# A change to a kernel

A Trainium2 kernel in raw Bass. Each change is traced through the code before it is run; then its result is given, and at the end why.

## The inputs

From the reference program:

~~~python
D_MODEL = 1024
BATCH = 1
SEQ = 256
DEPTH = 2
A_QK_DIM = 64
A_V_DIM = 2 * A_QK_DIM
A_WIDTH = D_MODEL // 2
A_HEADS = A_WIDTH // A_V_DIM
Q_BLOCK = 128
ROPE_THETA = 10000.0
POOL_WINDOWS = (2, 4, 8, 16)
B_WIDTH = D_MODEL // 2
POOL_GROUP = B_WIDTH // len(POOL_WINDOWS)
AB_IN = 3 * A_WIDTH + B_WIDTH
C_DIM = 128
C_HEADS = D_MODEL // C_DIM
C_IN = 4 * D_MODEL
CHUNK = 64
D_FF = ((8 * D_MODEL // 3 + 255) // 256) * 256
ALPHA = (2 * DEPTH) ** 0.25
BETA = (8 * DEPTH) ** -0.25
LN_EPS = 1e-5
N_AB = (DEPTH + 1) // 2
N_C = DEPTH // 2
kernel_name = "diffattn_pool_hgrn2_macaron_deepnorm"
_drawn_inputs = setup_inputs
def setup_inputs(seed: int = 0) -> dict:
    key = jax.random.key(seed)
    ks = jax.random.split(key, 20)
    def n(k, shape, s):
        return jax.random.normal(k, shape, jnp.float32) * s
    x = n(ks[0], (BATCH, SEQ, D_MODEL), 1.0)
    offsets = jax.random.randint(ks[1], (BATCH, 1), 0, 4096, dtype=jnp.int32)
    positions = offsets + jnp.arange(SEQ, dtype=jnp.int32)[None, :]
    return {
        "x": x,
        "positions": positions,
        "ln_gain": 1.0 + n(ks[2], (DEPTH, 3, D_MODEL), 0.05),
        "ln_bias": n(ks[3], (DEPTH, 3, D_MODEL), 0.02),
        "ffn1_w_in": n(ks[4], (DEPTH, D_MODEL, 2 * D_FF), D_MODEL ** -0.5),
        "ffn1_w_out": n(ks[5], (DEPTH, D_FF, D_MODEL), BETA * D_FF ** -0.5),
        "ffn2_w_in": n(ks[6], (DEPTH, D_MODEL, 2 * D_FF), D_MODEL ** -0.5),
        "ffn2_w_out": n(ks[7], (DEPTH, D_FF, D_MODEL), BETA * D_FF ** -0.5),
        "ab_w_in": n(ks[8], (N_AB, D_MODEL, AB_IN), D_MODEL ** -0.5),
        "ab_w_o": n(ks[9], (N_AB, A_WIDTH + B_WIDTH, D_MODEL), BETA * (A_WIDTH + B_WIDTH) ** -0.5),
        "diff_lambda": n(ks[10], (N_AB, 4, A_QK_DIM), 0.1),
        "diff_subln": 1.0 + n(ks[11], (N_AB, A_V_DIM), 0.05),
        "pool_w": n(ks[12], (N_AB, len(POOL_WINDOWS), POOL_GROUP, POOL_GROUP), POOL_GROUP ** -0.5),
        "pool_scale": 1.0 + n(ks[13], (N_AB, B_WIDTH), 0.1),
        "c_w_in": n(ks[14], (N_C, D_MODEL, C_IN), D_MODEL ** -0.5),
        "c_w_o": n(ks[15], (N_C, D_MODEL, D_MODEL), BETA * D_MODEL ** -0.5),
        "c_norm": 1.0 + n(ks[16], (N_C, C_DIM), 0.05),
        "hgrn_gamma": n(ks[17], (DEPTH, D_MODEL), 0.1),
    }
def setup_inputs(seed=0):
    import zlib
    import numpy as np
    out = dict(_drawn_inputs(seed))
    spreads = {}
    factors = {'diff_subln': 5.021, 'pool_scale': 2.676, 'c_norm': 5.266, 'hgrn_gamma': 8.0}
    for name, (base, spread) in spreads.items():
        noise = np.random.default_rng([zlib.crc32(name.encode()), seed]).standard_normal(out[name].shape)
        drawn = base * np.exp(spread * noise) if base else spread * noise
        out[name] = __import__('jax').numpy.asarray(drawn.astype(out[name].dtype))
    for name, factor in factors.items():
        out[name] = (out[name] * factor).astype(out[name].dtype)
    return out
~~~

## The kernel

This version passes the check below. Parts that the changes do not touch are left out, as marked.

~~~python
from contextlib import ExitStack
import concourse.bass as bass
from concourse import mybir
ALU = mybir.AluOpType
ACT = mybir.ActivationFunctionType
AX = mybir.AxisListType
F32 = mybir.dt.float32
F32R = mybir.dt.float32r
I32 = mybir.dt.int32
U8 = mybir.dt.uint8
P = 128
D = 1024
SEQ = 256
TT = SEQ // P
KB = D // P
D_FF = 2816
FC = 256
NC = D_FF // FC
# ... lines 19 to 28 stand in the diff
POOLS = (2, 4, 8, 16)
UNIT = 2048
RAW = 3
RING = 6
# ... lines 33 to 39 left out
ALPHA = (2 * DEPTH) ** 0.25
LN_EPS = 1e-5
LAMBDA_INIT = 0.2
SM_SCALE = 64 ** -0.5
# ... lines 44 to 53 left out
ORDER = ("F0", "AB", "F1", "F2", "C", "F3")
def build(nc, x, positions, ln_gain, ln_bias, ffn1_w_in, ffn1_w_out, ffn2_w_in, ffn2_w_out, ab_w_in, ab_w_o,
          diff_lambda, diff_subln, pool_w, pool_scale, c_w_in, c_w_o, c_norm, hgrn_gamma, consts, out):
    with ExitStack() as ctx:
        def sb(name, shape, dt=F32):
            return ctx.enter_context(nc.sbuf_tensor(name, shape, dt))
        def sem(name):
            return ctx.enter_context(nc.semaphore(name))
        raw = sb("raw", [P, RAW, UNIT])
        w_hi = sb("w_hi", [P, RING, UNIT], F32R)
        w_lo = sb("w_lo", [P, RING, UNIT], F32R)
        x_tok = sb("x_tok", [P, TT, D])
# ... lines 66 to 69 left out
        ffn_tok = sb("ffn_tok", [P, 2, TT, FC])
        ln_gb = sb("ln_gb", [P, 2, D])
        arena = sb("arena", [P, 8704])
# ... lines 73 to 94 left out
        G = bank[4:6]
        T = bank[6:8]
        PROD = [bank[5], bank[3], bank[2], bank[1], bank[0], bank[6], bank[7]]
        hT_hi_flat, hT_lo_flat = (a[:].rearrange("p a f -> p (a f)") for a in (hT_hi, hT_lo))
        PLAIN, SUMS = RING - 2, RING - 1
# ... lines 100 to 108 left out
        silu_ready, hid_ready, hidT_done, hidT_hi, hidT_lo = (
            sem("silu_ready"), sem("hid_ready"), sem("hidT_done"), sem("hidT_hi_ready"), sem("hidT_lo_ready"))
        hidT_copied, hid_step1, hid_step2, hid_sums = (
            sem("hidT_copied"), sem("hid_step1"), sem("hid_step2"), sem("hid_sums"))
        plain_hi, plain_lo, plain_used = sem("plain_hi"), sem("plain_lo"), sem("plain_used")
        w_step1, w_step2, w_sums = sem("w_step1"), sem("w_step2"), sem("w_sums")
# ... lines 115 to 121 stand in the diff
        y_done, var_ready, rstd_ready, x_ready = sem("y_done"), sem("var_ready"), sem("rstd_ready"), sem("x_ready")
        xT_done, xT_hi_ready, xT_lo_ready = sem("xT_done"), sem("xT_hi_ready"), sem("xT_lo_ready")
        dve_step, act_step, pool_step = sem("dve_step"), sem("act_step"), sem("pool_step")
        out_stored = sem("out_stored")
        S = {n: sem(n) for n in (
            "ab_tables_landed", "pool_tables_landed", "angles_ready", "sincos_ready", "lambda_products", "lambda_exps",
            "rope_done", "u_ready", "v_ready", "qkT_done", "qkT_ready",
            "scores_done", "maxima_ready", "probs_ready", "weights_ready", "weightsT_done", "weightsT_ready", "o_done",
            "eps_ready", "o_squares", "o_rms", "o_ready", "oT_done", "oT_hi", "oT_lo",
            "dT_done", "dT_ready", "poolT_done", "poolT_hi", "poolT_lo",
# ... lines 132 to 137 left out
        FFN_UNITS = 3 * NC
# ... lines 139 to 142 left out
        C_COLUMN = {"v": 4, "gate": 6}
# ... lines 144 to 152 left out
        FFN = {"F0": (0, ffn1_w_in, ffn1_w_out), "F1": (0, ffn2_w_in, ffn2_w_out),
               "F2": (1, ffn1_w_in, ffn1_w_out), "F3": (1, ffn2_w_in, ffn2_w_out)}
        NORMS = {"F0": (0, 0.5 / ALPHA), "AB": (1, 1.0 / ALPHA), "F1": (2, 0.5 / ALPHA),
                 "F2": (3, 0.5 / ALPHA), "C": (4, 1.0 / ALPHA), "F3": (5, 0.5 / ALPHA)}
        SILUS = {"F0": 0, "F1": 1, "F2": 2, "F3": 3}
        BEFORE_C = "F2" if "C" in ORDER else None
        BEFORE_AB = "F0" if "AB" in ORDER else None
# ... lines 160 to 163 left out
        MIX_SLOTS = {"AB": (2, 3, 0, 1, 4, 5) * 2, "C": (2, 3, 0, 1, 4, 5) * 2 + (2, 3, 0, 1, 2, 3, 4, 5)}
        FIRST_PAIR = {"F0": 0, "F1": 1, "F2": 0, "F3": 0}
        slot_of, nth, free_by = [], [], []
# ... lines 167 to 205 left out
        block = ctx.enter_context(nc.Block())
        def region(a, *shape):
            n = 1
            for s in shape:
                n *= s
            v = arena[:, a:a + n]
            if len(shape) == 2:
                v = v.rearrange("p (a b) -> p a b", a=shape[0])
            if len(shape) == 3:
                v = v.rearrange("p (a b c) -> p a b c", a=shape[0], b=shape[1])
            return v
# ... lines 217 to 254 left out
        gate = [region(1536, TT, 512), region(0, TT, 512)]
# ... lines 256 to 271 left out
        EXP_ENDS = EXP[0][:, 1, 0]
        EXP_TOTALS = (EXP[0][:, 1, 1, 0, P // 2 - 1:P // 2], EXP_ENDS[:, 1, 0:1])
        EXP_USED = [psum[:, 4:6].rearrange("p b f -> p (b f)")[:, P:], psum[:, 6:8].rearrange("p b f -> p (b f)")]
# ... lines 275 to 283 stand in the diff
        kept_both = region(0, 512)
        SUM_PLACES = {name: region(1536 if name == BEFORE_AB else 3584, 4, 512) for name in FFN}
        def exponent(n, t):
# ... lines 287 to 292 left out
        def _(sp):
            def raw_free(n, i=None):
                last = nth[n - RAW]
# ... lines 296 to 302 left out
            def load_halves(n_static, i, w, kh, parts, g0, c):
                raw_free(n_static, i)
                dst = raw[:, n_static % RAW].rearrange("p (k g f) -> p k g f", k=4, g=2)
# ... lines 306 to 383 left out
        def _(act):
            steps = [0]
            def step(ins):
                steps[0] += 1
                ins.then_inc(act_step, 1)
                act.wait_ge(act_step, steps[0])
# ... lines 390 to 395 left out
            def split_hi(n):
                if n >= N_UNITS:
                    return
                landed(n)
                freed(free_by[n])
                nc.scalar.copy(w_hi[:, slot_of[n]], raw[:, n % RAW]).then_inc(hi_ready, 1)
            def split_plain_hi(n):
                landed(n)
                freed(plain_free[nth[n] - 1])
                nc.scalar.copy(w_hi[:, PLAIN, 0:1536], raw[:, n % RAW, 512:]).then_inc(plain_hi, 1)
            def split_sums_hi(name, n):
                act.wait_ge(w_sums, nth[n])
                freed(sums_free[nth[n] - 1])
                nc.scalar.copy(w_hi[:, SUMS], SUM_PLACES[name].rearrange("p a f -> p (a f)")).then_inc(sums_hi, 1)
# ... lines 410 to 425 left out
            def ffn_silu(name, t, c, g):
                act.wait_ge(chunk_done[t], STD_CHUNK[c] + CHUNKS_BEFORE[name] + 1)
                nc.scalar.activation(ffn_tok[:, 0, t], g[:, 0:FC], ACT.Silu).then_inc(silu_ready, 1)
            def hidT_copy(name, c, src):
                f = SILUS[name]
                act.wait_ge(hidT_done, N_T * f + c + 1)
                if f or c:
                    act.wait_ge(hidT_lo, NH * f + c)
                if c:
                    act.wait_ge(late_lo, N_PROD * f + c)
                nc.scalar.copy(hid_places, src.rearrange("p (j t f) -> p j t f", j=2, t=TT)).then_inc(hidT_copied, 1)
            def hid_early_hi(name, c):
                f = SILUS[name]
                act.wait_ge(hid_sums, N_PROD * f + c + 1)
                if f or c:
                    act.wait_ge(early_used, (N_PROD - 1) * f + c)
                nc.scalar.copy(hT_hi_flat[:, EARLY], hid_blocks[:, EARLY_HID]).then_inc(hidT_hi, 1)
            def hid_late_hi(name, c):
                f = SILUS[name]
                if f or c:
                    act.wait_ge(sums_used, N_PROD * f + c)
                nc.scalar.copy(hT_hi_flat[:, LATE], hid_blocks[:, LATE_HID]).then_inc(late_hi, 1)
            def up_copy(name, c, b):
# ... lines 449 to 461 stand in the diff
                if m == 0:
                    ffn_silu(name, 0, 0, G[0])
                    ffn_silu(name, 1, 0, G[1])
# ... lines 465 to 475 left out
                else:
# ... lines 477 to 491 left out
                    hid_late_hi(name, 0)
                    act.wait_ge(hid_ready, hid + 3)
                    ffn_silu(name, 1, 1, G[1])
# ... lines 495 to 527 stand in the diff
                        nc.scalar.activation(kept[0], PROD[0], ACT.Copy, scale=NORMS[name][1]).then_inc(copied_out, 1)
                        split_hi(n + 3)
# ... lines 530 to 541 stand in the diff
                split_hi(n + 1)
                for t in range(TT):
                    ffn_silu(name, t, c, G[t])
# ... lines 545 to 550 left out
            def mix_ab(m):
# ... lines 552 to 566 left out
                for i in range(4):
                    act.wait_ge(S["qkT_done"], i + 1)
                    nc.scalar.activation((qT, kT)[i // 2][:, :, (i % 2) * P:(i % 2 + 1) * P],
                                         bank[i].rearrange("p (h f) -> p h f", h=4), ACT.Copy,
                                         scale=(SM_SCALE, 1.0)[i // 2]).then_inc(S["qkT_ready"], 1)
# ... lines 572 to 821 left out
        def _(dve):
            steps = [0]
            def step(ins):
                steps[0] += 1
                ins.then_inc(dve_step, 1)
                dve.wait_ge(dve_step, steps[0])
            def split_lo(n):
                if n >= N_UNITS:
                    return
                dve.wait_ge(hi_ready, nth[n])
                nc.vector.tensor_tensor(w_lo[:, slot_of[n]], raw[:, n % RAW], w_hi[:, slot_of[n]].bitcast(F32),
                                        ALU.subtract).then_inc(lo_ready, 1)
            def split_plain_lo(n):
                dve.wait_ge(plain_hi, nth[n])
                nc.vector.tensor_tensor(w_lo[:, PLAIN, 0:1536], raw[:, n % RAW, 512:],
                                        w_hi[:, PLAIN, 0:1536].bitcast(F32), ALU.subtract).then_inc(plain_lo, 1)
# ... lines 838 to 853 stand in the diff
                dve.wait_ge(sums_hi, nth[n])
                if halves:
                    for h, signal in enumerate((sums_half, sums_lo)):
                        cs = slice(h * D, (h + 1) * D)
                        nc.vector.tensor_tensor(w_lo[:, SUMS, cs],
                                                SUM_PLACES[name].rearrange("p a f -> p (a f)")[:, cs],
                                                w_hi[:, SUMS, cs].bitcast(F32), ALU.subtract).then_inc(signal, 1)
                    return
                nc.vector.tensor_tensor(w_lo[:, SUMS], SUM_PLACES[name].rearrange("p a f -> p (a f)"),
                                        w_hi[:, SUMS].bitcast(F32), ALU.subtract).then_inc(sums_lo, 1)
            def hidden_sums(name, c):
                f = SILUS[name]
                a = hid_blocks.rearrange("p (a f) -> p a f", f=P)
                a21, a22, s3, a11, a12, s1, s2, s4 = (a[:, b] for b in range(8))
# ... lines 868 to 874 stand in the diff
                nc.vector.tensor_tensor(s2, s1, a11, ALU.subtract).then_inc(hid_step2, 1)
                dve.wait_ge(hid_step2, N_PROD * f + c + 1)
                nc.vector.tensor_tensor(s4, a12, s2, ALU.subtract).then_inc(hid_sums, 1)
            def hid_early_lo(name, c):
                dve.wait_ge(hidT_hi, NH * SILUS[name] + c + 1)
                nc.vector.tensor_tensor(hT_lo_flat[:, EARLY], hid_blocks[:, EARLY_HID], hT_hi_flat[:, EARLY].bitcast(F32),
                                        ALU.subtract).then_inc(hidT_lo, 1)
            def hid_late_lo(name, c):
# ... lines 883 to 907 stand in the diff
                else:
                    dve.wait_ge(piece_hi, (PIECES - 1) * n + k + 1)
                cs = slice(k * 512, (k + 1) * 512)
# ... lines 911 to 916 left out
            def first_xT_split(t, h, k0=0):
                dve.wait_ge(xT_hi_ready, 2 * h + t + 1)
                dst = (slice(None), slice(4 * h + k0, 4 * h + 4), slice(t * P, (t + 1) * P))
                nc.vector.tensor_tensor(xT_lo[dst], T[t].rearrange("p (k f) -> p k f", k=4)[:, k0:],
                                        xT_hi[dst].bitcast(F32), ALU.subtract).then_inc(xT_lo_ready, 1)
            def xT_split(m, t):
                for h in range(2):
                    dve.wait_ge(xT_hi_ready, 4 * m + 2 * t + h + 1)
                    dst = (slice(None), slice(4 * h, 4 * h + 4), slice(t * P, (t + 1) * P))
                    nc.vector.tensor_tensor(xT_lo[dst], T[h].rearrange("p (k f) -> p k f", k=4),
                                            xT_hi[dst].bitcast(F32), ALU.subtract).then_inc(xT_lo_ready, 1)
# ... lines 928 to 933 stand in the diff
                    step(nc.vector.scalar_tensor_tensor(out=xs, in0=y[t][h], scalar=factor, in1=xs,
                                                        op0=ALU.mult, op1=ALU.add))
                    step(nc.vector.bn_stats(stats[:, t, h], xs))
# ... lines 937 to 963 left out
            def ffn_hidden(name, t, g, nth, hid):
                dve.wait_ge(silu_ready, 2 * SILUS[name] * len(STD_CHUNK) + nth + 1)
                nc.vector.tensor_tensor(hid, g[:, FC:2 * FC], ffn_tok[:, 0, t], ALU.mult).then_inc(hid_ready, 1)
            def ffn(name, m):
# ... lines 968 to 981 left out
                else:
# ... lines 983 to 987 left out
                    weight_sums(name, s0 + 4, 0)
                    weight_sums(name, s0 + 4, 1)
                    ffn_hidden(name, 0, G[1], 1, ffn_tok[:, 0, 0])
# ... lines 991 to 996 stand in the diff
                    ffn_hidden(name, 1, G[1], 3, ffn_tok[:, 0, 1])
                split_lo(s0 + 5)
# ... lines 999 to 1075 stand in the diff
                split_lo(n + 3)
            def beside(name, c):
# ... lines 1078 to 1097 stand in the diff
                nc.vector.scalar_tensor_tensor(out=kept_both, in0=PROD[6], scalar=factor, in1=kept[1],
                                               op0=ALU.mult, op1=ALU.add).then_inc(moved_out, 1)
            def last_hidT(name, t):
                dve.wait_ge(hidT_hi, NC + t + SILUS[name] * NH)
                nc.vector.tensor_tensor(tile_half(hT_lo[:, 1], t), tile_half(T[0], t),
                                        tile_half(hT_hi[:, 1], t).bitcast(F32), ALU.subtract).then_inc(hidT_lo, 1)
            def rope_tables(part):
# ... lines 1105 to 1120 left out
                if part == 2:
# ... lines 1122 to 1124 left out
                    for a in range(2):
                        ins = nc.vector.tensor_tensor_reduce(out=ang[:, 2], in0=lamv[:, 2 * a], in1=lamv[:, 2 * a + 1],
                                                             scale=1.0, scalar=0.0, op0=ALU.mult, op1=ALU.add,
# ... lines 1128 to 1231 left out
            def layer_c_tables():
                dve.wait_ge(S["c_tables_landed"], 32)
                nc.vector.tensor_copy(decay[:].rearrange("p t b n f -> p (t b n f)").rearrange("p (a f) -> p a f", f=P),
                                      stage)
# ... lines 1236 to 1481 left out
        def _(pool):
            steps = [0]
            def step(ins):
                steps[0] += 1
                ins.then_inc(pool_step, 1)
                pool.wait_ge(pool_step, steps[0])
# ... lines 1488 to 1490 left out
            def load_gb(n):
                l, j = divmod(n, 3)
                for a, src in enumerate((ln_gain, ln_bias)):
                    pool.dma_start(ln_gb[:, a], src[l, j:j + 1].to_broadcast([P, D])).then_inc(gb_landed, 16)
            def norm(n):
                for t in range(TT):
# ... lines 1497 to 1509 stand in the diff
                pool.dma_start(pos_i[:], positions[0].rearrange("(t p) -> p t", p=P)
                               ).then_inc(S["ab_tables_landed"], 16)
                pool.dma_start(invf, consts[:, C_INVF:C_INVF + 32]).then_inc(S["ab_tables_landed"], 16)
                pool.dma_start(lamv.rearrange("p a b -> p (a b)"),
                               diff_lambda.rearrange("n a b -> n (a b)").to_broadcast([P, 256])
                               ).then_inc(S["ab_tables_landed"], 16)
                pool.dma_start(cols[:, 0:1], diff_subln.rearrange("n p -> p n")).then_inc(S["ab_tables_landed"], 16)
# ... lines 1517 to 1523 stand in the diff
            load_gb(0)
            for n, name in enumerate(ORDER):
# ... lines 1526 to 1534 left out
                if name == "C":
                    for hd in range(8):
                        pool.wait_ge(S["head_squares"], 2 * hd + 2)
                        cs = slice(2 * (hd % 2), 2 * (hd % 2) + 2)
                        step(nc.gpsimd.tensor_scalar(ssq[:, 0, cs], ssq[:, 0, cs], 1.0 / P, LN_EPS,
                                                     ALU.mult, ALU.add))
                        nc.gpsimd.tensor_tensor(ssq[:, 1, cs], ssq[:, 0, cs], mhalf[:, 0:2], ALU.pow
# ... lines 1542 to 1548 stand in the diff
                    for l in range(2):
                        pool.dma_start(gam[:, l], hgrn_gamma[l:l + 1].to_broadcast([P, D])
# ... lines 1551 to 1557 left out
        def _(pe):
# ... lines 1559 to 1666 left out
            def rows(n, t, a_hi, a_lo, first, last, free, y, ks, hs, fresh, rest):
# ... lines 1668 to 1670 left out
                for places in order:
                    work = []
                    for k, h in places:
                        cs = slice(k * D + h * 512, k * D + (h + 1) * 512)
# ... lines 1675 to 1693 left out
            B_OF = ((PLAIN, 0), (PLAIN, 2), (PLAIN, 1), (SUMS, 3), (SUMS, 0), (SUMS, 1), (SUMS, 2))
            ALONE = (0, 4, 5, 6)
            def products(name, n, i, c, which, used=None, first=False, last=False, half=False):
# ... lines 1697 to 1699 left out
                for p in which:
                    slot, part = B_OF[p]
# ... lines 1702 to 1709 stand in the diff
                    pe.wait_ge(sums_half, 1)
# ... lines 1711 to 1717 stand in the diff
            def hidden_T(name, readings, dst, tiles=(0, 1)):
                pe.wait_ge(hid_ready, 2 * SILUS[name] * len(STD_CHUNK) + readings[-1][0] + 1)
                for t, (_, src) in zip(tiles, readings):
                    for j in range(2):
                        ins = nc.tensor.transpose(dst[:, j * SEQ + t * P:j * SEQ + (t + 1) * P],
                                                  src[:, j * P:(j + 1) * P], ident[:])
# ... lines 1724 to 1730 stand in the diff
                    pe.wait_ge(up_copied, before)
                for kh in range(2):
                    pe.wait_ge(hi_ready, nth[n + kh])
# ... lines 1734 to 1738 left out
                for kh in range(2):
                    pe.wait_ge(lo_ready, nth[n + kh])
                    for k in range(4):
                        at = k * 512 + g * FC + j * P
# ... lines 1743 to 1840 stand in the diff
                token_rest(last, 3, 6).then_inc(sums_used, 1)
            def ffn(name, m):
                s0, f = phases[name], SILUS[name]
                hid = 2 * f * len(STD_CHUNK)
# ... lines 1845 to 1853 left out
                else:
# ... lines 1855 to 1860 left out
                    project(s0 + 2, None, 1, G[1], FIRST[2:])
                    project(s0 + 2, None, 1, G[1], SECOND)
                products(name, s0 + 4, None, 0, (1, 2), None, True)
# ... lines 1864 to 1874 stand in the diff
                pe.wait_ge(copied_out, 2 * f + 1)
                project(a, None, 1, G[1], FIRST)
# ... lines 1877 to 1888 stand in the diff
                    xT(m + 1, 0)
                down(name, a + 3, c, 1, 1, False, True, hs=(1,))
            def mix_ab(m):
# ... lines 1892 to 2244 left out
~~~

## The check

Each version is built for the chip and then run in the instruction-level simulator with its race detector on. The run must end, and the outputs must be finite and agree with the reference within bounds. A version can fail by a data race, a semaphore race, a deadlock, NaN or inf, wrong values, a read of memory that it has not written, or a refusal by the build. The simulator fills memory that was never written with NaN and refuses most reads of bytes that still belong to an earlier tile. The race detector takes semaphore waits and drains, with what follows from them, as order. Queue order serves between TensorE's matmuls and transposes, except in the row-tile case below; on another engine it does not order a compute instruction's write after an earlier compute instruction's read, whatever the distance. It also counts as data races, when nothing orders them, two engines on one PSUM bank and 32-partition quadrant, reads included; two matmuls from different row tiles of one tiling mode into one bank and quadrant; and two Pool instructions in which different Q7 cores both read or both write the same 16 partitions, the cores being counted from each operand's start partition. A wait on an engine's compute instruction covers its earlier compute instructions. Most reads of SBUF or PSUM bytes last written under another tensor's name are refused, padding included.

## Change 1, to the kernel above

~~~diff
--- before.py
+++ after.py
@@ -19,10 +19,10 @@
 NPAIR = (NC - 3) // 2
 NH = NC + 1
 N_PROD = NC - 2
-N_COPY = 3
-FIRST_FM = 3
+N_COPY = 2
+FIRST_FM = 2
 N_FM = NC - 1 - FIRST_FM
-STD_CHUNK = {0: 0, 1: 1, 2: 2, NC - 1: 3}
+STD_CHUNK = {0: 0, 1: 1, NC - 1: 2}
 N_T = N_COPY + 2
 N_STD = 2 * NC + 2
 HEADS_A = 4
@@ -115,7 +115,8 @@
         sums_hi, sums_lo, sums_used = sem("sums_hi"), sem("sums_lo"), sem("sums_used")
         sums_half = sem("sums_half")
         up_done, up_copied = sem("up_done"), sem("up_copied")
-        halves_added = [sem(f"halves_added{b}") for b in range(4)]
+        gate_added = [sem(f"gate_added{j}") for j in range(2)]
+        up_added, x_added = sem("up_added"), [sem(f"x_added{i}") for i in range(5)]
         gate_silu, hid_product = sem("gate_silu"), sem("hid_product")
         early_used, late_hi, late_lo = sem("early_used"), sem("late_hi"), sem("late_lo")
         pairs_done, copied_out, moved_out = sem("pairs_done"), sem("copied_out"), sem("moved_out")
@@ -275,9 +276,9 @@
         decay_sums = (hT_hi, hT_lo)
         hid_blocks = region(0, 1024)
         hid_places = bass.AP(hid_blocks.tensor, hid_blocks.offset, [hid_blocks.ap[0], (P, 2), (3 * P, 2), (1, P)])
-        first_halves = ffn_tok[:].rearrange("p a t f -> p (a t f)").rearrange("p (b f) -> p b f", b=2)
-        HALVES = {name: [first_halves[:, 0], first_halves[:, 1], region(5376 if name == BEFORE_AB else 6656, 512),
-                         region(8192 if name == BEFORE_AB else 7168, 512)] for name in FFN}
+        GATES = ffn_tok[:].rearrange("p a t f -> p (a t f)").rearrange("p (b f) -> p b f", b=2)
+        UPS = {name: bass.AP(arena[:].tensor, arena[:].offset + (5376 if name == BEFORE_AB else 6656),
+                             [arena[:].ap[0], (8192 - 5376 if name == BEFORE_AB else 512, 2), (1, 512)]) for name in FFN}
         EARLY, LATE = slice(2 * P, 7 * P), slice(0, 2 * P)
         EARLY_HID, LATE_HID = slice(3 * P, 8 * P), slice(P, 3 * P)
         kept = [region(1024, 512), region(512, 512)]
@@ -449,13 +450,12 @@
                 f = SILUS[name]
                 act.wait_ge(up_done, 4 * (N_FM * f + c - FIRST_FM) + b + 1)
                 if c > FIRST_FM:
-                    act.wait_ge(hid_product, 2 * (N_FM * f + c - FIRST_FM - 1) + b // 2 + 1)
-                dst = HALVES[name][b]
-                nc.scalar.copy(dst, G[0]).then_inc(up_copied, 1)
-            def up_silu(name, c, j):
-                act.wait_ge(halves_added[2 * j], 16 * (N_FM * SILUS[name] + c - FIRST_FM + 1))
-                gate = HALVES[name][2 * j][:, 0:SEQ]
-                nc.scalar.activation(gate, gate, ACT.Silu).then_inc(gate_silu, 1)
+                    act.wait_ge(hid_product, N_FM * f + c - FIRST_FM)
+                nc.scalar.copy((UPS[name] if b // 2 else GATES)[:, b % 2], G[0]).then_inc(up_copied, 1)
+            def gates_silu(name, c):
+                for j in range(2):
+                    act.wait_ge(gate_added[j], 16 * (N_FM * SILUS[name] + c - FIRST_FM + 1))
+                nc.scalar.activation(GATES[:, :, 0:SEQ], GATES[:, :, 0:SEQ], ACT.Silu).then_inc(gate_silu, 1)
             def ffn(name, m):
                 s0, f = phases[name], SILUS[name]
                 hid = 2 * f * len(STD_CHUNK)
@@ -495,33 +495,16 @@
                 split_hi(s0 + 6)
                 hidT_copy(name, 1, G[0])
                 split_plain_hi(s0 + 7)
-                n = s0 + 3 * 2 + 1
-                hid_early_hi(name, 1)
-                hid_late_hi(name, 1)
-                if m:
-                    split_hi(n + 1)
-                ffn_silu(name, 0, 2, G[0])
-                if m == 0:
-                    split_hi(n + 1)
-                split_sums_hi(name, n)
-                split_hi(n + 2)
-                ffn_silu(name, 1, 2, G[0])
-                split_plain_hi(n + 3)
-                hidT_copy(name, 2, G[0])
                 last = NC - 2
                 for c in range(FIRST_FM, NC - 1):
                     n = s0 + 3 * c + 1
                     split_hi(n + 1)
-                    if c == FIRST_FM:
-                        hid_early_hi(name, c - 1)
+                    hid_early_hi(name, c - 1)
                     up_copy(name, c, 0)
                     split_hi(n + 2)
-                    if c > FIRST_FM:
-                        hid_early_hi(name, c - 1)
                     hid_late_hi(name, c - 1)
                     up_copy(name, c, 1)
                     split_sums_hi(name, n)
-                    up_silu(name, c, 0)
                     up_copy(name, c, 2)
                     if c == last:
                         act.wait_ge(plain_used, N_PROD * (f + 1))
@@ -530,12 +513,12 @@
                     else:
                         split_plain_hi(n + 3)
                     up_copy(name, c, 3)
-                    up_silu(name, c, 1)
+                    gates_silu(name, c)
                 n, c = s0 + FFN_UNITS - 1, NC - 1
                 act.wait_ge(pairs_done, f + 1)
-                nc.scalar.activation(SUM_PLACES[name][:, 0], PROD[4], ACT.Copy, scale=NORMS[name][1]
+                nc.scalar.activation(SUM_PLACES[name][:, 0], PROD[4], ACT.Copy, scale=-NORMS[name][1]
                                      ).then_inc(copied_out, 1)
-                act.wait_ge(hid_product, 2 * N_FM * (f + 1))
+                act.wait_ge(hid_product, N_FM * (f + 1))
                 act.wait_ge(sums_used, N_PROD * (f + 1))
                 nc.scalar.copy(hT_hi[:, 0], hid_blocks[:, 0:512]).then_inc(hidT_hi, 1)
                 split_hi(n)
@@ -838,16 +821,16 @@
             def weight_sums(name, n, part):
                 w = raw[:, n % RAW].rearrange("p (a f) -> p a f", a=4)
                 b12, b11, b22, b21 = (w[:, a] for a in range(4))
-                t1, t2, t3, t4 = (SUM_PLACES[name][:, a] for a in range(4))
+                t1, t2, _, t4 = (SUM_PLACES[name][:, a] for a in range(4))
                 if part == 0:
                     dve.wait_ge(raw_landed[n % RAW], 32 * (n // RAW))
                     if nth[n] > 1:
                         dve.wait_ge(sums_lo, nth[n] - 1)
-                    nc.vector.tensor_tensor(t1, b12, b11, ALU.subtract).then_inc(w_step1, 1)
-                    nc.vector.tensor_tensor(t3, b22, b12, ALU.subtract)
+                    nc.vector.tensor_tensor(SUM_PLACES[name][:, 0:3:2], w[:, 1:3], b12.unsqueeze(1).to_broadcast([P, 2, 512]),
+                                            ALU.subtract).then_inc(w_step1, 1)
                 else:
                     dve.wait_ge(w_step1, nth[n])
-                    nc.vector.tensor_tensor(t2, b22, t1, ALU.subtract).then_inc(w_step2, 1)
+                    nc.vector.tensor_tensor(t2, b22, t1, ALU.add).then_inc(w_step2, 1)
                     dve.wait_ge(w_step2, nth[n])
                     nc.vector.tensor_tensor(t4, b21, t2, ALU.subtract).then_inc(w_sums, 1)
             def split_sums_lo(name, n, halves=False):
@@ -868,7 +851,7 @@
                 if c < FIRST_FM:
                     dve.wait_ge(hidT_copied, N_COPY * f + c + 1)
                 else:
-                    dve.wait_ge(hid_product, 2 * (N_FM * f + c - FIRST_FM + 1))
+                    dve.wait_ge(hid_product, N_FM * f + c - FIRST_FM + 1)
                 nc.vector.tensor_tensor(s1, a21, a22, ALU.add).then_inc(hid_step1, 1)
                 nc.vector.tensor_tensor(s3, a11, a21, ALU.subtract)
                 dve.wait_ge(hid_step1, N_PROD * f + c + 1)
@@ -883,25 +866,21 @@
                 dve.wait_ge(late_hi, N_PROD * SILUS[name] + c + 1)
                 nc.vector.tensor_tensor(hT_lo_flat[:, LATE], hid_blocks[:, LATE_HID], hT_hi_flat[:, LATE].bitcast(F32),
                                         ALU.subtract).then_inc(late_lo, 1)
-            def last_up_add(name, c):
+            def up_add(name, c):
                 f = SILUS[name]
-                both = HALVES[name][3]
+                ups = UPS[name]
                 dve.wait_ge(up_copied, 4 * (N_FM * f + c - FIRST_FM + 1))
-                nc.vector.tensor_tensor(both[:, 0:SEQ], both[:, 0:SEQ], both[:, SEQ:], ALU.add
-                                        ).then_inc(halves_added[3], 1)
-            def up_product(name, c, j):
+                nc.vector.tensor_tensor(ups[:, :, 0:SEQ], ups[:, :, 0:SEQ], ups[:, :, SEQ:], ALU.add
+                                        ).then_inc(up_added, 1)
+            def up_product(name, c):
                 f = SILUS[name]
-                gate, up = (HALVES[name][2 * j + g][:, 0:SEQ].rearrange("p (t f) -> p t f", t=TT) for g in range(2))
-                if c == NC - 2:
-                    dst = hid_blocks[:, j * SEQ:(j + 1) * SEQ].rearrange("p (t f) -> p t f", t=TT)
-                else:
-                    dst = hid_places[:, j]
-                if j == 0:
-                    dve.wait_ge(hidT_lo, NH * f + c)
-                    dve.wait_ge(late_lo, N_PROD * f + c)
-                dve.wait_ge(gate_silu, 2 * (N_FM * f + c - FIRST_FM) + j + 1)
-                dve.wait_ge(halves_added[2 * j + 1], (1 if j else 16) * (N_FM * f + c - FIRST_FM + 1))
-                nc.vector.tensor_tensor(dst, up, gate, ALU.mult).then_inc(hid_product, 1)
+                gates, ups = (a[:, :, 0:SEQ].rearrange("p j (t f) -> p j t f", t=TT) for a in (GATES, UPS[name]))
+                dst = hid_places if c < NC - 2 else hid_blocks[:, 0:512].rearrange("p (j t f) -> p j t f", j=2, t=TT)
+                dve.wait_ge(hidT_lo, NH * f + c)
+                dve.wait_ge(late_lo, N_PROD * f + c)
+                dve.wait_ge(gate_silu, N_FM * f + c - FIRST_FM + 1)
+                dve.wait_ge(up_added, N_FM * f + c - FIRST_FM + 1)
+                nc.vector.tensor_tensor(dst, ups, gates, ALU.mult).then_inc(hid_product, 1)
             def split_lo_piece(n, k):
                 if k == PIECES - 1:
                     dve.wait_ge(hi_ready, n + 1)
@@ -928,6 +907,9 @@
             def norm_stats(name, t):
                 n, factor = NORMS[name]
                 y = Y if name in FFN else Y_MIX[name]
+                if name in FFN:
+                    for i in ((2, 4), (0, 1, 3))[t]:
+                        dve.wait_ge(x_added[i], 16 * (SILUS[name] + 1))
                 for h in range(2):
                     dve.wait_ge(y_done, 4 * n + 2 * t + h + 1)
                     xs = x_tok[:, t, h * 512:(h + 1) * 512]
@@ -991,6 +973,8 @@
                     split_plain_lo(s0 + 4)
                     split_sums_lo(name, s0 + 4)
                     ffn_hidden(name, 1, G[0], 2, ffn_tok[:, 1, 1])
+                    if name == "F1" and BEFORE_C:
+                        layer_c_tables()
                     hidden_sums(name, 0)
                     hid_early_lo(name, 0)
                     hid_late_lo(name, 0)
@@ -999,77 +983,39 @@
                 split_lo(s0 + 6)
                 hidden_sums(name, 1)
                 split_plain_lo(s0 + 7)
-                n = s0 + 3 * 2 + 1
-                hid_early_lo(name, 1)
-                hid_late_lo(name, 1)
-                weight_sums(name, n, 0)
-                if m == 0:
-                    ffn_hidden(name, 0, G[0], 4, ffn_tok[:, 1, 0])
-                weight_sums(name, n, 1)
-                beside(name, 2)
-                if m:
-                    ffn_hidden(name, 0, G[0], 4, ffn_tok[:, 1, 0])
-                split_lo(n + 1)
-                split_sums_lo(name, n)
-                if m == 0:
-                    ffn_hidden(name, 1, G[0], 5, ffn_tok[:, 1, 1])
-                split_lo(n + 2)
-                if m:
-                    ffn_hidden(name, 1, G[0], 5, ffn_tok[:, 1, 1])
-                split_plain_lo(n + 3)
                 last = NC - 2
                 for c in range(FIRST_FM, NC - 1):
                     n = s0 + 3 * c + 1
-                    if c == FIRST_FM:
+                    if c > FIRST_FM:
+                        up_add(name, c - 1)
+                        up_product(name, c - 1)
                         hidden_sums(name, c - 1)
-                        weight_sums(name, n, 0)
-                        weight_sums(name, n, 1)
-                        hid_early_lo(name, c - 1)
-                        hid_late_lo(name, c - 1)
-                        split_lo(n + 1)
-                    else:
-                        last_up_add(name, c - 1)
-                        weight_sums(name, n, 0)
-                        up_product(name, c - 1, 1)
-                        hidden_sums(name, c - 1)
-                        weight_sums(name, n, 1)
-                        split_lo(n + 1)
-                        hid_early_lo(name, c - 1)
-                        hid_late_lo(name, c - 1)
+                    weight_sums(name, n, 0)
+                    weight_sums(name, n, 1)
+                    hid_early_lo(name, c - 1)
+                    split_lo(n + 1)
+                    hid_late_lo(name, c - 1)
                     beside(name, c)
                     split_lo(n + 2)
                     split_sums_lo(name, n)
-                    up_product(name, c, 0)
-                    if c == last:
-                        dve.wait_ge(copied_out, 2 * f + 1)
-                        add_to_x(1, slice(512, D), kept[0])
-                    else:
+                    if c < last:
                         split_plain_lo(n + 3)
-                last_up_add(name, last)
-                up_product(name, last, 1)
+                split_lo(n + 3)
+                up_add(name, last)
+                up_product(name, last)
                 n, c = s0 + FFN_UNITS - 1, NC - 1
-                split_lo(n - 1)
-                dve.wait_ge(copied_out, 2 * f + 2)
-                first = add_to_x(1, slice(0, 512), SUM_PLACES[name][:, 0])
-                second = add_to_x(0, slice(0, 512), SUM_PLACES[name][:, 0])
                 dve.wait_ge(hidT_hi, NH * f + c)
                 nc.vector.tensor_tensor(hT_lo[:, 0], hid_blocks[:, 0:512], hT_hi[:, 0].bitcast(F32), ALU.subtract
                                         ).then_inc(hidT_lo, 1)
                 sums_out(name)
                 split_lo(n)
-                dve.wait_ge(moved_out, 2 * f + 2)
-                dve.wait_ge(dve_step, first)
-                add_to_x(1, slice(0, 512), kept[1])
-                ffn_hidden(name, 0, G[0], 6, ffn_tok[:, 1, 0])
-                dve.wait_ge(dve_step, second)
-                x0 = x_tok[:, 0].rearrange("p (h f) -> p h f", h=2)
-                step(nc.vector.tensor_tensor(x0, x0, kept_both.unsqueeze(1).to_broadcast([P, 2, 512]), ALU.add))
+                ffn_hidden(name, 0, G[0], 4, ffn_tok[:, 1, 0])
                 split_lo(n + 1)
                 last_hidT(name, 0)
                 split_lo(n + 2)
                 norm_stats(name, 0)
                 norm_gain(name, 0, (0,))
-                ffn_hidden(name, 1, G[1], 7, ffn_tok[:, 1, 1])
+                ffn_hidden(name, 1, G[1], 5, ffn_tok[:, 1, 1])
                 norm_gain(name, 0, (1,))
                 last_hidT(name, 1)
                 norm_scale(name, 0)
@@ -1078,20 +1024,17 @@
                 if name == BEFORE_AB and c in (4, 5, 6):
                     rope_tables(c - 4)
                 if name == "F1" and BEFORE_C:
-                    if c == 2:
-                        layer_c_tables()
                     if c in (4, 5, 6, 7):
                         lower_bound_args(c - 4)
                 if name == BEFORE_C and c in (3, 4, 5, 6):
                     lower_bound_total(c - 3)
                 if name == BEFORE_C and c in (7, 8, 9):
                     lower_bound(c - 7)
-            def add_to_x(t, cs, part):
-                steps[0] += 1
-                nc.vector.tensor_tensor(x_tok[:, t, cs], x_tok[:, t, cs], part, ALU.add).then_inc(dve_step, 1)
-                return steps[0]
             def sums_out(name):
                 f, factor = SILUS[name], NORMS[name][1]
+                dve.wait_ge(copied_out, 2 * f + 2)
+                dve.wait_ge(sums_used, N_PROD * (f + 1))
+                dve.wait_ge(hidT_lo, NH * f + NC - 1)
                 nc.vector.scalar_tensor_tensor(out=kept[1], in0=PROD[5], scalar=factor, in1=kept[0],
                                                op0=ALU.mult, op1=ALU.add).then_inc(moved_out, 1)
                 dve.wait_ge(moved_out, 2 * f + 1)
@@ -1497,13 +1440,29 @@
                     pool.wait_ge(var_ready, 2 * n + t + 1)
                     nc.gpsimd.tensor_tensor(rstd[:, t:t + 1], veps[:, t:t + 1], mhalf[:, 0:1], ALU.pow
                                             ).then_inc(rstd_ready, 1)
-            def add_halves(name, chunks=range(FIRST_FM, NC - 1)):
+            def add_gates(name, chunks):
                 for c in chunks:
-                    for b in range(3):
-                        block = 4 * (N_FM * SILUS[name] + c - FIRST_FM) + b + 1
-                        pool.wait_ge(up_copied, block)
-                        both = HALVES[name][b]
-                        pool.dma_start(both[:, 0:SEQ], both[:, SEQ:], accum_op=ALU.add).then_inc(halves_added[b], 16)
+                    for j in range(2):
+                        pool.wait_ge(up_copied, 4 * (N_FM * SILUS[name] + c - FIRST_FM) + j + 1)
+                        pool.dma_start(GATES[:, j, 0:SEQ], GATES[:, j, SEQ:], accum_op=ALU.add).then_inc(gate_added[j], 16)
+            def add_to_x(i, t, cs, part):
+                pool.dma_start(x_tok[:, t, cs], part, accum_op=ALU.add).then_inc(x_added[i], 16)
+            def add_sums(name):
+                f = SILUS[name]
+                low, high = slice(0, 512), slice(512, D)
+                pool.wait_ge(copied_out, 2 * f + 1)
+                add_to_x(0, 1, high, kept[0])
+                pool.wait_ge(copied_out, 2 * f + 2)
+                add_to_x(1, 1, low, SUM_PLACES[name][:, 0])
+                add_to_x(2, 0, low, SUM_PLACES[name][:, 0])
+                pool.wait_ge(moved_out, 2 * f + 1)
+                pool.wait_ge(x_added[1], 16 * (f + 1))
+                add_to_x(3, 1, low, kept[1])
+                pool.wait_ge(moved_out, 2 * f + 2)
+                pool.wait_ge(x_added[2], 16 * (f + 1))
+                pool.dma_start(x_tok[:, 0].rearrange("p (h f) -> p h f", h=2),
+                               kept_both.unsqueeze(1).to_broadcast([P, 2, 512]), accum_op=ALU.add
+                               ).then_inc(x_added[4], 16)
             pool.wait_ge(lo_ready, RAW + 1)
             with nc.allow_non_contiguous_dma(reason="a few columns of parameters"):
                 pool.dma_start(causal[:], consts[:, C_CAUSAL:C_CAUSAL + P]).then_inc(S["ab_tables_landed"], 16)
@@ -1517,7 +1476,7 @@
                 pool.dma_start(cols[:, 1:2], c_norm.rearrange("n p -> p n")).then_inc(S["pool_tables_landed"], 16)
                 pool.dma_start(cols[:, 2:6], pool_scale[0].rearrange("(g p) -> p g", p=P)
                                ).then_inc(S["pool_tables_landed"], 16)
-                add_halves("F0", (3, 4))
+                add_gates("F0", (2, 3))
                 pool.dma_start(poolw, pool_w[0].rearrange("g p f -> p g f")).then_inc(S["pool_tables_landed"], 16)
                 pool.dma_start(band, consts[:, C_BAND:C_DECAY].rearrange("p (g f) -> p g f", g=4)
                                ).then_inc(S["pool_tables_landed"], 16)
@@ -1542,7 +1501,8 @@
                                                 ).then_inc(S["head_rms"], 1)
                     load_gb(n)
                 if name in FFN:
-                    add_halves(name, range(5 if name == "F0" else FIRST_FM, NC - 1))
+                    add_gates(name, range(4 if name == "F0" else FIRST_FM, NC - 1))
+                    add_sums(name)
                 norm(n)
                 pool.wait_ge(x_ready, 4 * (n + 1))
                 if name == "AB":
@@ -1702,8 +1662,7 @@
                     ts, cs = slice(A_OF[p] * P, (A_OF[p] + 1) * P), slice(part * 512, (part + 1) * 512)
                     work.append((PROD[p], hT_hi_flat[:, ts], hT_lo_flat[:, ts], w_hi[:, slot, cs], w_lo[:, slot, cs],
                                  first, last and p in ALONE))
-                late = 3 in which
-                pe.wait_ge(late_hi if late else hidT_hi, c + (N_PROD if late else NH) * f + 1)
+                pe.wait_ge(hidT_hi, NH * f + c + 1)
                 pe.wait_ge(plain_hi if plain else sums_hi, count)
                 high_passes(work)
                 if half:
@@ -1711,7 +1670,7 @@
                 else:
                     pe.wait_ge(plain_lo if plain else sums_lo, count)
                 weight_rest_passes(work)
-                pe.wait_ge(late_lo if late else hidT_lo, c + (N_PROD if late else NH) * f + 1)
+                pe.wait_ge(hidT_lo, NH * f + c + 1)
                 ins = token_rest_passes(work, True)
                 if used is not None:
                     ins.then_inc(used, 1)
@@ -1724,7 +1683,7 @@
                 ins.then_inc(hidT_done, 1)
             def up_block(name, n, c, b):
                 before = 4 * (N_FM * SILUS[name] + c - FIRST_FM) + b
-                j, g = divmod(b, 2)
+                g, j = divmod(b, 2)
                 if c == FIRST_FM and b == 0:
                     pe.wait_ge(hidT_copied, N_COPY * (SILUS[name] + 1))
                 else:
@@ -1743,98 +1702,47 @@
                         ins = nc.tensor.matmul(G[0][:, 0:SEQ], w_lo[:, slot_of[n + kh], at:at + P],
                                                xT_hi[:, 4 * kh + k], start=False, stop=kh == 1 and k == 3)
                 ins.then_inc(up_done, 1)
-            def product(p, a, w, stop=False):
+            def product(p, a, w, start=False, stop=False):
                 slot, part = B_OF[p]
                 return nc.tensor.matmul(PROD[p], a[:, A_OF[p] * P:(A_OF[p] + 1) * P],
-                                        w[:, slot, part * 512:(part + 1) * 512], start=False, stop=stop)
-            def high(*which):
+                                        w[:, slot, part * 512:(part + 1) * 512], start=start, stop=stop)
+            def high(*which, start=False):
                 for p in which:
-                    ins = product(p, hT_hi_flat, w_hi)
-                return ins
+                    product(p, hT_hi_flat, w_hi, start)
             def weight_rest(*which):
                 for p in which:
-                    ins = product(p, hT_hi_flat, w_lo)
-                return ins
+                    product(p, hT_hi_flat, w_lo)
             def token_rest(last, *which):
                 for p in which:
-                    ins = product(p, hT_lo_flat, w_hi, last and p in ALONE)
+                    ins = product(p, hT_lo_flat, w_hi, stop=last and p in ALONE)
                 return ins
-            def token_chunk(name, s0, c):
+            def feature_chunk(name, s0, c):
                 f, n = SILUS[name], s0 + 3 * c - 1
-                p, hid, hidden = n + 2, 2 * f * len(STD_CHUNK) + 2 * c, NH * f + c
-                pe.wait_ge(hidT_copied, N_COPY * f + c)
-                project(n, None, 0, G[0])
+                p, last, hidden = n + 2, c == NC - 2, NH * f + c
+                up_block(name, n, c, 0)
+                late_products(name, p - 3, c - 2, c == FIRST_FM)
+                up_block(name, n, c, 1)
                 pe.wait_ge(hidT_hi, hidden)
                 pe.wait_ge(plain_hi, nth[p])
                 high(0, 1, 2)
                 pe.wait_ge(plain_lo, nth[p])
-                weight_rest(0, 1, 2)
-                pe.wait_ge(hid_ready, hid + 1)
-                project(n, None, 1, G[0])
-                pe.wait_ge(hidT_lo, hidden)
-                token_rest(False, 0, 1, 2).then_inc(plain_used, 1)
-                pe.wait_ge(sums_hi, nth[p])
-                high(4, 5)
-                pe.wait_ge(sums_lo, nth[p])
-                weight_rest(4)
-                hidden_T(name, ((c * 2, ffn_tok[:, 1, 0]), (c * 2 + 1, ffn_tok[:, 1, 1])), G[0])
-                weight_rest(5)
-                token_rest(False, 4, 5).then_inc(early_used, 1)
-                pe.wait_ge(late_hi, N_PROD * f + c)
-                high(3, 6)
-            def feature_chunk(name, s0, c):
-                f, n = SILUS[name], s0 + 3 * c - 1
-                p, last, first = n + 2, c == NC - 2, c == FIRST_FM
-                hidden, late = NH * f + c, N_PROD * f + c
-                up_block(name, n, c, 0)
-                if first:
-                    weight_rest(3, 6)
-                    pe.wait_ge(late_lo, late - 1)
-                    token_rest(False, 3, 6).then_inc(sums_used, 1)
-                    pe.wait_ge(hidT_hi, hidden)
-                    pe.wait_ge(plain_hi, nth[p])
-                    high(0)
-                elif c == FIRST_FM + 1:
-                    high(6)
-                    weight_rest(3, 6)
-                    pe.wait_ge(late_lo, late - 1)
-                    token_rest(False, 3, 6).then_inc(sums_used, 1)
-                else:
-                    late_products(name, p - 3, c - 2)
-                up_block(name, n, c, 1)
-                if first:
-                    high(1, 2)
-                else:
-                    pe.wait_ge(hidT_hi, hidden)
-                    pe.wait_ge(plain_hi, nth[p])
-                    high(0, 1, 2)
-                pe.wait_ge(plain_lo, nth[p])
                 weight_rest(0, 1)
-                if first:
-                    weight_rest(2)
                 up_block(name, n, c, 2)
-                if not first:
-                    weight_rest(2)
+                weight_rest(2)
                 pe.wait_ge(hidT_lo, hidden)
                 token_rest(last, 0, 1, 2).then_inc(plain_used, 1)
                 pe.wait_ge(sums_hi, nth[p])
                 high(4)
-                if first:
-                    high(5)
                 up_block(name, n, c, 3)
-                if not first:
-                    high(5)
+                high(5)
                 pe.wait_ge(sums_lo, nth[p])
                 weight_rest(4, 5)
                 token_rest(last, 4, 5).then_inc(pairs_done if last else early_used, 1)
-                if first:
-                    pe.wait_ge(late_hi, late)
-                    high(3)
-            def late_products(name, p, c, last=False):
+            def late_products(name, p, c, first=False, last=False):
                 f = SILUS[name]
                 pe.wait_ge(late_hi, N_PROD * f + c + 1)
                 pe.wait_ge(sums_hi, nth[p])
-                high(3, 6)
+                high(3, 6, start=first)
                 pe.wait_ge(sums_lo, nth[p])
                 weight_rest(3, 6)
                 pe.wait_ge(late_lo, N_PROD * f + c + 1)
@@ -1864,11 +1772,9 @@
                 hidden_T(name, ((2 if m == 0 else 1, ffn_tok[:, 0, 0]), (3, ffn_tok[:, 0, 1])), G[0])
                 products(name, s0 + 4, None, 0, (0,), plain_used, True)
                 products(name, s0 + 4, None, 0, (4, 5), early_used, True, half=m == 0)
-                products(name, s0 + 4, None, 0, (3, 6), sums_used, True)
-                token_chunk(name, s0, 2)
                 for c in range(FIRST_FM, NC - 1):
                     feature_chunk(name, s0, c)
-                late_products(name, s0 + FFN_UNITS - 5, NC - 3, True)
+                late_products(name, s0 + FFN_UNITS - 5, NC - 3, last=True)
                 a, c = s0 + FFN_UNITS - 4, NC - 1
                 pe.wait_ge(up_copied, 4 * N_FM * (f + 1))
                 project(a, None, 0, G[0])
@@ -1877,12 +1783,12 @@
                 pe.wait_ge(copied_out, 2 * f + 2)
                 down(name, a + 2, c - 1, 0, 0, True, False, (0,))
                 pe.wait_ge(moved_out, 2 * f + 1)
-                hidden_T(name, ((6, ffn_tok[:, 1, 0]),), T[0], (0,))
+                hidden_T(name, ((4, ffn_tok[:, 1, 0]),), T[0], (0,))
                 down(name, a + 2, c - 1, 0, 0, False, False, (1,))
                 down(name, a + 3, c, 1, 0, False, True)
                 project(a, None, 1, G[1], SECOND)
                 down(name, a + 2, c - 1, 0, 1, False, False, (0,))
-                hidden_T(name, ((7, ffn_tok[:, 1, 1]),), T[0], (1,))
+                hidden_T(name, ((5, ffn_tok[:, 1, 1]),), T[0], (1,))
                 down(name, a + 2, c - 1, 0, 1, False, False, (1,))
                 down(name, a + 3, c, 1, 1, False, True, hs=(0,))
                 if m + 1 < len(ORDER):
~~~

### Trace

1. The hunks, in order.
   - Constants: `N_COPY` and `FIRST_FM` go from 3 to 2, so `N_FM` = 11-1-2 = 8, `STD_CHUNK` = {0:0, 1:1, 10:2} and `N_T` = 4.
   - Semaphores: four `halves_added` become two `gate_added`, `up_added` and five `x_added`.
   - Buffers: `HALVES` becomes `GATES` (over `ffn_tok`) and `UPS` (arena, same columns).
   - ACT: `up_copy` gets a new destination, one `gates_silu` covers both halves, the chunk 2 token code goes, and `PROD[4]` is scaled by a negative factor.
   - DVE: `weight_sums` changes sign and merges two subtractions, `up_add` and `up_product` are merged, `norm_stats` gets waits, `layer_c_tables` moves, and the adds to x leave.
   - Pool: `add_gates`, and `add_sums` as accumulating DMAs.
   - PE: `products` loses its late case, `divmod` is swapped, `token_chunk` goes, and `late_products` gets a start flag.

2. Do the per-layer counts still add up? `hidT_copied` gets two copies (chunks 0 and 1), matching `N_COPY*(f+1)`. `hidT_done` gets chunks 0 and 1 plus two last tiles, 4 = `N_T`. `hidT_hi` gets early halves 0..8 (9), then `hT_hi[:, 0]`, then two tiles: 12 = `NH`. `sums_used` gets eight late products at chunks 2..9 plus one after the loop: 9 = `N_PROD`. `plain_used` gets 1+8 = 9. `early_used` gets 1 plus chunks 2..8, 8 = `N_PROD-1`, and chunk 9 raises `pairs_done`. Token readings per layer are 0..5, and the last chunk uses 4 and 5 in `ffn_hidden` and in `hidden_T`. All agree.

3. Is the first late product right? At c=2, n = s0+5 and p = s0+7, so `late_products(name, p - 3, c - 2, c == FIRST_FM)` is unit s0+4, hidden chunk 0, start=True. `high(3, 6, start=first)` starts banks 1 and 7, and the two rest passes accumulate. It waits for `late_hi` 1, `sums_hi`, `sums_lo` and `late_lo` 1. At c=9 it is chunk 7, and the call after the loop is chunk 8 at s0+28. Each chunk 0..8 appears once, and no remaining `products` call holds 3 or 6.

4. Could PE, ACT and DVE wait in a circle at c=2? ACT: `split_hi(s0+8)`, `hid_early_hi(1)` (hid_sums 2, early_used 1), `up_copy` 0, `split_hi(s0+9)`, `hid_late_hi(1)`, which waits for `sums_used` 1. PE raises that after block 0, before block 1, with ACT not blocking it. DVE: `hidden_sums(1)`, `weight_sums`, `hid_early_lo`, `split_lo(s0+8)`, `hid_late_lo`, `split_lo(s0+9)`, `split_sums_lo`, each except `weight_sums` after its ACT partner. PE then needs `plain_lo` (already issued) and `sums_hi`, which ACT gives before `up_copy` 2. Middle trip c=5: DVE's `up_add(4)` needs four copies of chunk 4, and PE issued block 3 of it after `sums_hi` only. Last trip c=9: `kept[0]` waits for `plain_used`, raised before block 3, and `up_copy` 3 follows. No cycle shows. The `free_by` construction is left out.

5. Does chunk 2 overwrite token data still in use? `up_copy(2, 0)` writes `GATES[:, 0]`, i.e. `ffn_tok[:, 0]`, which `hidden_T` for chunk 1 reads. `pe.wait_ge(hidT_copied, N_COPY * (SILUS[name] + 1))` precedes block 0, and ACT waits for `up_done`, a later PE instruction. The same wait frees bank 4 from `hidT_copy`.

6. Is the gate path ordered? With `g, j = divmod(b, 2)` blocks 0 and 1 are gates, and `up_copy` sends `b // 2 == 0` to `GATES`. Pool waits for count 4*(8f+c-2)+j+1, then accumulates, and `gate_added[j]` reaches 16 per chunk. A DMA's full 16 means its data has landed, per the Trainium skill's "DMA: Bandwidth & Descriptors". `gates_silu` waits for both. The next chunk's copy waits for `hid_product` = 8f+c-2, and the product itself waited for `gate_silu` and `up_added`. For c=3 that is 1, the product of chunk 2. The last chunk's `ffn_hidden` write into `ffn_tok[:, 1, 0]` follows `silu_ready`, which ACT raises after waiting for all eight products.

7. Are the merged product's operands sound? `hid_places` and both inputs are [P,2,2,128], three free dimensions, which the three 3-D patterns of the vector two-tensor form hold. `hidT_lo` and `late_lo` at c cover all earlier reads of `hid_blocks`. `UPS` spans 5376 and 8192 before AB, else 6656 and 7168: the old columns, inside 8704.

8. UPS is now written one chunk sooner; does `stage` suffer in F1? `layer_c_tables()` is now issued before `hidden_sums(name, 0)`. ACT reaches `up_copy(2, …)` only after `hid_early_hi` has waited for `hid_sums`, a later DVE instruction, so the read of `stage` is finished. The table loads themselves stand in unseen lines; nothing printed makes them depend on F1's progress.

9. Does the new sign survive? The four parts are b12, b11, b22, b21. `w[:, 1:3]` minus b12 into places 0 and 2 gives t1 = b11-b12 (negated) and t3 = b22-b12 (as before). t2 = b22+t1 = b22-b12+b11, as before, so t4 stands. Only (SUMS, 0) is negated, `B_OF[4]`, so only `PROD[4]`, and its sole printed evacuation has `scale=-NORMS[name][1]`. Bank 0 is restarted by `down(… True …)` after `copied_out` 2f+2. The single instruction increments `w_step1`, covering both outputs. The values agree.

10. Do the adds to x race? Add 0 (tile 1, high) follows `copied_out` 2f+1. Adds 1 and 2 follow 2f+2. Add 3 touches add 1's bytes and waits for `x_added[1]` full; add 4 covers tile 0 and waits for `x_added[2]`. Accumulating DMAs on the same bytes need exactly such waits per the same page. Add 4's repeated source is allowed, and its destination names each element once. `norm_stats` waits for (2, 4) on tile 0 and (0, 1, 3) on tile 1, the right sets, at 16*(f+1), one increment per FFN. Accumulation is issued from Pool, as the skill requires.

11. Are the sources written and stable? `kept_both` covers `hid_blocks` 0:512, read by the last hidden split; `sums_out` waits for `hidT_lo` 12f+10, that split's own increment. `kept[1]` lies over the sums blocks, whose reads ended before the product of chunk 9. `sums_used` covers bank 7 and `copied_out` 2f+2 follows `pairs_done` for bank 6. DVE awaits each tile's DMAs before that tile's `x_ready`, hence before the next phase reuses their source columns along the printed chain.

12. Does Pool's queue stall the end? `add_gates` for chunks 4..9, then `add_sums`, then `norm`, match the order in which ACT and DVE produce. In F0, (2, 3) plus `range(4, 10)` makes all eight. DVE's `sums_out` does not wait for Pool. The `poolw` load now follows chunk 3 instead of 4; its place is not printed.

13. Weighing: counts, sign, regions and waits all close on printed lines. The riskiest new access is the chain of accumulating DMAs on `x_tok`, closed by `pool.wait_ge(x_added[1], …)`, `pool.wait_ge(x_added[2], …)` and the `x_added` loop in `norm_stats`. The remaining doubt sits in left-out slot tables and arena places. The forecast is a pass.

Verdict before the run: it passes the check (chance of passing: 83 in 100).

### Result

The version passed the check. It also gave the right result on a Trainium2 chip.

## Why change 1 passed

A near version failed with a data race:

~~~text
RaceCondition: Single-core race (core 0)
WRITE(arena) without proper synchronization with prior op READ(arena) which is DVE instruction #340, but this WRITE is only synchronized with DVE instructions through #336.
Prior Instruction I-3162 : DVE TensorCopy wait:S[c_tables_landed]>=32 out=[dt.float32r@decay_set:[[2048, 128], [1, 2048]]] in=[dt.float32@arena_set+5632:[[8704, 128], [1, 2048]]] 
Current Instruction I-1285 : ACT TensorCopy wait:S[up_done]>=35 out=[dt.float32@arena_set+6656:[[8704, 128], [1, 512]]] in=[dt.float32@psum_set+1024:[[4096, 128], [1, 512]]]  update:S[up_copied]++1
~~~

From that version to this one:

~~~diff
--- before.py
+++ after.py
@@ -974,4 +974,6 @@
                     split_sums_lo(name, s0 + 4)
                     ffn_hidden(name, 1, G[0], 2, ffn_tok[:, 1, 1])
+                    if name == "F1" and BEFORE_C:
+                        layer_c_tables()
                     hidden_sums(name, 0)
                     hid_early_lo(name, 0)
@@ -1023,6 +1025,4 @@
                     rope_tables(c - 4)
                 if name == "F1" and BEFORE_C:
-                    if c == 2:
-                        layer_c_tables()
                     if c in (4, 5, 6, 7):
                         lower_bound_args(c - 4)
~~~

The easiest place to break was the arena overlap in F1. In the message, `layer_c_tables()` reads arena columns 5632 to 7679. F1's `UPS` halves start at 6656 and 7168, 512 wide each, so both lie inside that range.

Lowering `FIRST_FM` to 2 makes chunk 2 the first to write them. The near version still issued the table copy in `beside` at c == 2, after `hidden_sums(name, 1)` and `weight_sums`. ACT's wait `up_done` >= 35 is 4*8+2+1, the copy of block 2 in chunk 2, the first into `UPS`. ACT knew DVE only through #336, likely the `w_sums` subtraction: in issue order the early split, `split_lo(n + 1)` and the late split follow, then the copy, #340. Nothing ordered the write after that read.

Here the copy is issued before `hidden_sums(name, 0)`. ACT's `hid_early_hi(name, c - 1)` at c == 2 waits on `hid_sums`, raised by a later DVE instruction, before any `up_copy`. The deciding rule is the check's statement: a wait on an engine's compute instruction covers its earlier compute instructions.

In the kernel before the change, `beside(name, 2)` ran in token chunk 2 and the first up copies came in chunk 3, behind `hid_early_hi(name, 2)`'s wait on a later `hid_sums`.

The trace in hindsight. The forecast was right. Step 8 decided the case: it placed the `stage` read before `hidden_sums(name, 0)` and named the `hid_sums` wait that closes it, although step 13 ranked the `x_tok` chain as riskier.

Step 4 is false in "issued block 3 of it after `sums_hi` only": `feature_chunk` also waits on `hidT_hi`, `plain_hi`, `plain_lo` and `hidT_lo` before that block, and `up_block` waits on `up_copied`. No cycle follows from these.

Steps 4, 8, 12 and 13 left open the slot tables, the table loads and the `poolw` place, in lines not printed. The pass settles them for the simulator; the chip run also gave the right result.

To carry over. When a change makes a buffer's first write come one chunk earlier, find every read of overlapping columns under another name, and check that the writer already waits on that read or, where it is a compute instruction, on a later compute instruction of its engine.
